# Expert FFN input modulation moved from GpSimd row arithmetic to ScalarE after the gather and transpose

A Trainium2 kernel in raw Bass, reviewed for correctness before it was run.

## The reference

~~~python
import math
import jax
import jax.numpy as jnp
from jax import lax
import numpy as np
D_MODEL = 1024
BATCH = 1
SEQ = 128
DEPTH = 1
DEC_BATCH = 1
DEC_SEQ = 512
PAST_LEN = 128
GRID_W = 64
HEAD_DIM = 64
NA_HEADS = D_MODEL // (2 * HEAD_DIM)
DIFF_HEADS = D_MODEL // (4 * HEAD_DIM)
NA_WIDTH = NA_HEADS * HEAD_DIM
DIFF_WIDTH = DIFF_HEADS * 2 * HEAD_DIM
MIX_WIDTH = NA_WIDTH + DIFF_WIDTH
QKV_WIDTH = 3 * NA_WIDTH + 3 * DIFF_WIDTH
NA_WIN_H = 8
NA_WIN_W = 16
N_EXPERTS = 16
EC_CAPACITY_FACTOR = 2
D_FF = int(math.ceil(8 * D_MODEL / 3 / 128)) * 128
ROPE_THETA = 10000.0
Q_BLOCK = 128
NORM_EPS = 1e-5
NEG_INF = -1e30
DEEPNORM_ALPHA = (2.0 * DEPTH) ** 0.25
DEEPNORM_BETA = (8.0 * DEPTH) ** -0.25
kernel_name = "hybrid_na_diffattn_ec_moe_dit_step"
def _layer_norm(x, g, b):
    xf = x.astype(jnp.float32)
    mu = jnp.mean(xf, axis=-1, keepdims=True)
    var = jnp.mean(jnp.square(xf - mu), axis=-1, keepdims=True)
    return ((xf - mu) * lax.rsqrt(var + NORM_EPS)).astype(x.dtype) * g + b
def _rms_norm(x, g):
    xf = x.astype(jnp.float32)
    return (xf * lax.rsqrt(jnp.mean(xf * xf, axis=-1, keepdims=True) + NORM_EPS)).astype(x.dtype) * g
def _modulation(cvec, w_ada, b_ada):
    m = jax.nn.silu(cvec) @ w_ada + b_ada
    return jnp.split(m[..., None, :], 6, axis=-1)
def _axial_rope(n_tokens):
    t = jnp.arange(n_tokens)
    row = (t // GRID_W).astype(jnp.float32)
    col = (t % GRID_W).astype(jnp.float32)
    half = HEAD_DIM // 2
    inv = ROPE_THETA ** (-jnp.arange(0, half, 2, dtype=jnp.float32) / half)
    ang_r = row[:, None] * inv[None, :]
    ang_c = col[:, None] * inv[None, :]
    ang = jnp.concatenate([ang_r, ang_r, ang_c, ang_c], axis=-1)
    return jnp.cos(ang), jnp.sin(ang)
def _rot_half(x):
    x1, x2 = jnp.split(x, 2, axis=-1)
    return jnp.concatenate([-x2, x1], axis=-1)
def _apply_rope(x, cos, sin):
    xr, xc = jnp.split(x, 2, axis=-1)
    rot = jnp.concatenate([_rot_half(xr), _rot_half(xc)], axis=-1)
    return x * cos.astype(x.dtype) + rot * sin.astype(x.dtype)
def _project(h, w_in):
    b, s, _ = h.shape
    qkv = h @ w_in
    cuts = [NA_WIDTH, 2 * NA_WIDTH, 3 * NA_WIDTH,
            3 * NA_WIDTH + DIFF_WIDTH, 3 * NA_WIDTH + 2 * DIFF_WIDTH]
    na_q, na_k, na_v, df_q, df_k, df_v = jnp.split(qkv, cuts, axis=-1)
    def na_heads(t):
        return t.reshape(b, s, NA_HEADS, HEAD_DIM).transpose(0, 2, 1, 3)
    def diff_qk(t):
        return t.reshape(b, s, DIFF_HEADS, 2, HEAD_DIM).transpose(0, 2, 3, 1, 4)
    df_v = df_v.reshape(b, s, DIFF_HEADS, 2 * HEAD_DIM).transpose(0, 2, 1, 3)
    return na_heads(na_q), na_heads(na_k), na_heads(na_v), diff_qk(df_q), diff_qk(df_k), df_v
def _dense_attention(q, k, v):
    b, h, sq, d = q.shape
    nblk = sq // Q_BLOCK
    qb = q.reshape(b, h, nblk, Q_BLOCK, d).transpose(2, 0, 1, 3, 4)
    def block(qblk):
        s = jnp.einsum("bhqd,bhkd->bhqk", qblk, k, preferred_element_type=jnp.float32) * (d ** -0.5)
        p = jax.nn.softmax(s, axis=-1).astype(v.dtype)
        return jnp.einsum("bhqk,bhkd->bhqd", p, v)
    o = lax.map(block, qb)
    return o.transpose(1, 2, 0, 3, 4).reshape(b, h, sq, d)
def _diff_attention(q, k, v, lam):
    b, h, _, sq, d = q.shape
    nblk = sq // Q_BLOCK
    qb = q.reshape(b, h, 2, nblk, Q_BLOCK, d).transpose(3, 0, 1, 2, 4, 5)
    def block(qblk):
        s = jnp.einsum("bhmqd,bhmkd->bhmqk", qblk, k, preferred_element_type=jnp.float32) * (d ** -0.5)
        p = jax.nn.softmax(s, axis=-1)
        a = (p[:, :, 0] - lam * p[:, :, 1]).astype(v.dtype)
        return jnp.einsum("bhqk,bhke->bhqe", a, v)
    o = lax.map(block, qb)
    return o.transpose(1, 2, 0, 3, 4).reshape(b, h, sq, 2 * d)
def _neighbourhood_attention(q, k, v, k_ctx, v_ctx, rpb):
    b, h, s, d = q.shape
    rows = s // GRID_W
    kh = min(NA_WIN_H, rows)
    kw = NA_WIN_W
    r = jnp.arange(rows)
    w = jnp.arange(GRID_W)
    r0 = jnp.clip(r - kh // 2, 0, rows - kh)
    band_rows = r0[:, None] + jnp.arange(kh)[None, :]
    c0 = jnp.clip(w - kw // 2, 0, GRID_W - kw)
    in_win = (w[None, :] >= c0[:, None]) & (w[None, :] < c0[:, None] + kw)
    row_off = band_rows - r[:, None] + (NA_WIN_H - 1)
    col_off = jnp.clip(w[None, :] - w[:, None], -(kw - 1), kw - 1) + (NA_WIN_W - 1)
    bias = rpb[:, row_off[:, None, :, None], col_off[None, :, None, :]]
    qg = q.reshape(b, h, rows, GRID_W, d)
    kg = k.reshape(b, h, rows, GRID_W, d)[:, :, band_rows]
    vg = v.reshape(b, h, rows, GRID_W, d)[:, :, band_rows]
    scale = d ** -0.5
    s_loc = jnp.einsum("bhrwd,bhrijd->bhrwij", qg, kg, preferred_element_type=jnp.float32) * scale
    s_loc = s_loc + bias[None].astype(jnp.float32)
    s_loc = jnp.where(in_win[None, None, None, :, None, :], s_loc, NEG_INF)
    s_ctx = jnp.einsum("bhrwd,bhld->bhrwl", qg, k_ctx, preferred_element_type=jnp.float32) * scale
    n_loc = kh * GRID_W
    s_all = jnp.concatenate([s_loc.reshape(b, h, rows, GRID_W, n_loc), s_ctx], axis=-1)
    p = jax.nn.softmax(s_all, axis=-1).astype(v.dtype)
    p_loc = p[..., :n_loc].reshape(b, h, rows, GRID_W, kh, GRID_W)
    p_ctx = p[..., n_loc:]
    o = (jnp.einsum("bhrwij,bhrijd->bhrwd", p_loc, vg)
         + jnp.einsum("bhrwl,bhld->bhrwd", p_ctx, v_ctx))
    return o.reshape(b, h, s, d)
def _merge_heads(na_o, df_o, subln_g, lambda_init, w_out):
    b, _, s, _ = na_o.shape
    df_o = _rms_norm(df_o, subln_g) * (1.0 - lambda_init)
    o = jnp.concatenate([na_o.transpose(0, 2, 1, 3).reshape(b, s, NA_WIDTH),
                         df_o.transpose(0, 2, 1, 3).reshape(b, s, DIFF_WIDTH)], axis=-1)
    return o @ w_out
def _context_attention(h, w_in, w_out, lam, lambda_init, subln_g):
    na_q, na_k, na_v, df_q, df_k, df_v = _project(h, w_in)
    na_o = _dense_attention(na_q, na_k, na_v)
    df_o = _diff_attention(df_q, df_k, df_v, lam)
    out = _merge_heads(na_o, df_o, subln_g, lambda_init, w_out)
    return out, na_k, na_v, df_k, df_v
def _latent_attention(h, ck_na, cv_na, ck_df, cv_df, w_in, w_out, rpb, lam, lambda_init, subln_g):
    s = h.shape[1]
    na_q, na_k, na_v, df_q, df_k, df_v = _project(h, w_in)
    cos, sin = _axial_rope(s)
    df_q = _apply_rope(df_q, cos, sin)
    df_k = _apply_rope(df_k, cos, sin)
    na_o = _neighbourhood_attention(na_q, na_k, na_v, ck_na, cv_na, rpb)
    df_o = _diff_attention(df_q,
                           jnp.concatenate([ck_df, df_k], axis=3),
                           jnp.concatenate([cv_df, df_v], axis=2), lam)
    return _merge_heads(na_o, df_o, subln_g, lambda_init, w_out)
def _expert_choice_ffn(h, w_router, w_gate, w_up, w_down):
    b, n, d = h.shape
    cap = EC_CAPACITY_FACTOR * n // N_EXPERTS
    aff = jax.nn.softmax(jnp.einsum("bnd,de->bne", h, w_router,
                                    preferred_element_type=jnp.float32), axis=-1)
    g, idx = lax.top_k(jnp.swapaxes(aff, 1, 2), cap)
    xs = jax.vmap(lambda hb, ib: hb[ib])(h, idx)
    a = jnp.einsum("becd,edf->becf", xs, w_gate)
    u = jnp.einsum("becd,edf->becf", xs, w_up)
    y = jnp.einsum("becf,efd->becd", jax.nn.silu(a) * u, w_down) * g[..., None].astype(h.dtype)
    return jax.vmap(lambda yb, ib: jnp.zeros((n, d), h.dtype).at[ib.reshape(-1)].add(yb.reshape(-1, d)))(y, idx)
def setup_inputs(seed: int = 0) -> dict:
    key = jax.random.key(seed)
    ks = jax.random.split(key, 26)
    f32 = jnp.float32
    nrm = lambda k, shape: jax.random.normal(k, shape, f32)
    nrel_h, nrel_w = 2 * NA_WIN_H - 1, 2 * NA_WIN_W - 1
    return {
        "x_prompt": nrm(ks[0], (BATCH, SEQ, D_MODEL)),
        "x_sample": nrm(ks[1], (DEC_BATCH, DEC_SEQ, D_MODEL)),
        "cache_na_k": nrm(ks[2], (DEC_BATCH, DEPTH, NA_HEADS, PAST_LEN, HEAD_DIM)),
        "cache_na_v": nrm(ks[3], (DEC_BATCH, DEPTH, NA_HEADS, PAST_LEN, HEAD_DIM)),
        "cache_diff_k": nrm(ks[4], (DEC_BATCH, DEPTH, DIFF_HEADS, 2, PAST_LEN, HEAD_DIM)),
        "cache_diff_v": nrm(ks[5], (DEC_BATCH, DEPTH, DIFF_HEADS, PAST_LEN, 2 * HEAD_DIM)),
        "c": nrm(ks[6], (DEC_BATCH, D_MODEL)),
        "c_ctx": nrm(ks[7], (D_MODEL,)),
        "w_ada": nrm(ks[8], (DEPTH, D_MODEL, 6 * D_MODEL)) * (0.5 * D_MODEL ** -0.5),
        "b_ada": nrm(ks[9], (DEPTH, 6 * D_MODEL)) * 0.01,
        "w_in": nrm(ks[10], (DEPTH, D_MODEL, QKV_WIDTH)) * D_MODEL ** -0.5,
        "w_out": nrm(ks[11], (DEPTH, MIX_WIDTH, D_MODEL)) * (MIX_WIDTH ** -0.5 * DEEPNORM_BETA),
        "na_rel_bias": nrm(ks[12], (DEPTH, NA_HEADS, nrel_h, nrel_w)) * 0.1,
        "lambda_q1": nrm(ks[13], (DEPTH, HEAD_DIM)) * 0.1,
        "lambda_k1": nrm(ks[14], (DEPTH, HEAD_DIM)) * 0.1,
        "lambda_q2": nrm(ks[15], (DEPTH, HEAD_DIM)) * 0.1,
        "lambda_k2": nrm(ks[16], (DEPTH, HEAD_DIM)) * 0.1,
        "subln_g": 1.0 + 0.01 * nrm(ks[17], (DEPTH, 2 * HEAD_DIM)),
        "ln1_g": 1.0 + 0.01 * nrm(ks[18], (DEPTH, D_MODEL)),
        "ln1_b": 0.01 * nrm(ks[19], (DEPTH, D_MODEL)),
        "ln2_g": 1.0 + 0.01 * nrm(ks[20], (DEPTH, D_MODEL)),
        "ln2_b": 0.01 * nrm(ks[21], (DEPTH, D_MODEL)),
        "w_router": nrm(ks[22], (DEPTH, D_MODEL, N_EXPERTS)) * D_MODEL ** -0.5,
        "w_gate": nrm(ks[23], (DEPTH, N_EXPERTS, D_MODEL, D_FF)) * D_MODEL ** -0.5,
        "w_up": nrm(ks[24], (DEPTH, N_EXPERTS, D_MODEL, D_FF)) * D_MODEL ** -0.5,
        "w_down": nrm(ks[25], (DEPTH, N_EXPERTS, D_FF, D_MODEL)) * (D_FF ** -0.5 * DEEPNORM_BETA),
    }
def reference(x_prompt, x_sample, cache_na_k, cache_na_v, cache_diff_k, cache_diff_v, c, c_ctx,
              w_ada, b_ada, w_in, w_out, na_rel_bias, lambda_q1, lambda_k1, lambda_q2, lambda_k2,
              subln_g, ln1_g, ln1_b, ln2_g, ln2_b, w_router, w_gate, w_up, w_down):
    xp = x_prompt
    xs = x_sample
    na_k_list, na_v_list, df_k_list, df_v_list = [], [], [], []
    for l in range(DEPTH):
        lambda_init = 0.8 - 0.6 * math.exp(-0.3 * l)
        lam = (jnp.exp(jnp.sum((lambda_q1[l] * lambda_k1[l]).astype(jnp.float32)))
               - jnp.exp(jnp.sum((lambda_q2[l] * lambda_k2[l]).astype(jnp.float32)))
               + lambda_init)
        sh1, sc1, g1, sh2, sc2, g2 = _modulation(c_ctx, w_ada[l], b_ada[l])
        a, nk, nv, dk, dv = _context_attention(xp * (1.0 + sc1) + sh1, w_in[l], w_out[l],
                                               lam, lambda_init, subln_g[l])
        xp = _layer_norm(DEEPNORM_ALPHA * xp + g1 * a, ln1_g[l], ln1_b[l])
        f = _expert_choice_ffn(xp * (1.0 + sc2) + sh2, w_router[l], w_gate[l], w_up[l], w_down[l])
        xp = _layer_norm(DEEPNORM_ALPHA * xp + g2 * f, ln2_g[l], ln2_b[l])
        na_k_list.append(nk)
        na_v_list.append(nv)
        df_k_list.append(dk)
        df_v_list.append(dv)
        sh1, sc1, g1, sh2, sc2, g2 = _modulation(c, w_ada[l], b_ada[l])
        a = _latent_attention(xs * (1.0 + sc1) + sh1, cache_na_k[:, l], cache_na_v[:, l],
                              cache_diff_k[:, l], cache_diff_v[:, l], w_in[l], w_out[l],
                              na_rel_bias[l], lam, lambda_init, subln_g[l])
        xs = _layer_norm(DEEPNORM_ALPHA * xs + g1 * a, ln1_g[l], ln1_b[l])
        f = _expert_choice_ffn(xs * (1.0 + sc2) + sh2, w_router[l], w_gate[l], w_up[l], w_down[l])
        xs = _layer_norm(DEEPNORM_ALPHA * xs + g2 * f, ln2_g[l], ln2_b[l])
    new_na_k = jnp.stack(na_k_list, axis=1)
    new_na_v = jnp.stack(na_v_list, axis=1)
    new_diff_k = jnp.stack(df_k_list, axis=1)
    new_diff_v = jnp.stack(df_v_list, axis=1)
    return (xp, xs, new_na_k, new_na_v, new_diff_k, new_diff_v)
_drawn_inputs = setup_inputs
def setup_inputs(seed=0):
    import zlib
    import numpy as np
    out = dict(_drawn_inputs(seed))
    spreads = {}
    factors = {'cache_na_k': 8.0,
     'cache_na_v': 7.101,
     'cache_diff_k': 5.381,
     'cache_diff_v': 4.487,
     'b_ada': 4.227,
     'na_rel_bias': 64.0,
     'lambda_q1': 8.0,
     'lambda_k1': 200.0,
     'lambda_q2': 8.0,
     'lambda_k2': 8.0,
     'subln_g': 192.188,
     'ln1_g': 5.6,
     'ln1_b': 17.691,
     'ln2_g': 188.074,
     'ln2_b': 187.682}
    for name, (base, spread) in spreads.items():
        noise = np.random.default_rng([zlib.crc32(name.encode()), seed]).standard_normal(out[name].shape)
        drawn = base * np.exp(spread * noise) if base else spread * noise
        out[name] = jnp.asarray(drawn.astype(out[name].dtype))
    for name, factor in factors.items():
        out[name] = (out[name] * factor).astype(out[name].dtype)
    return out
~~~

## The kernel before

This version passed the check below.

Parts that the change does not touch are left out, as marked.

~~~python
import math
from contextlib import ExitStack
import numpy as np
import concourse.bass as bass
from concourse import mybir
from concourse.alu_op_type import AluOpType as ALU
F32 = mybir.dt.float32
F32R = mybir.dt.float32r
U32 = mybir.dt.uint32
ACT = mybir.ActivationFunctionType
AX_X = mybir.AxisListType.X
P = 128
D = 1024
KT = D // P
HALF_K = KT // 2
CTX = 128
LAT = 512
TOK = CTX + LAT
TT = TOK // P
GRID = 64
ROWS = LAT // GRID
HD = 64
GROUPS = 4
WIN_H, WIN_W = 8, 16
TILE_COLS = P // ROWS
KEY_COLS = 2 * TILE_COLS
NEAR = KEY_COLS * ROWS
NAK = NEAR + CTX
KEY_COL0 = (0, 8, 24, 32)
KINDS = (0, 1, 1, 2)
SHIFTS = (0, -8, -16)
HEADS = 2 * GROUPS
E = 16
CAP_L = 2 * LAT // E
CAP_C = 2 * CTX // E
CAP = CAP_L + CAP_C
STREAM = 96
SPLITS = 4
FF = 2816
FT = FF // P
CW = 2048
FPC = 2
NC_F = FT // FPC
RING = 6
ADA_CHUNKS = 24
OUT_CHUNKS = 4
FIRST_EXPERT_CHUNK = ADA_CHUNKS + OUT_CHUNKS
PIECES = 3 * NC_F
EXPERT_CHUNKS = E * PIECES
ALPHA = 2.0 ** 0.25
EPS = 1e-5
LAMBDA_INIT = 0.8 - 0.6 * math.exp(-0.3 * 0)
SCALE = HD ** -0.5
FAR = 1e30
class Tally:
    def __init__(self, sem):
        self.sem, self.k = sem, 0
def build(nc, a):
    ctx = ExitStack()
    with ctx:
        def sem(name):
            return ctx.enter_context(nc.semaphore(name))
        ring = ctx.enter_context(nc.sbuf_tensor("ring", [P, RING, CW], F32))
        ps = ctx.enter_context(nc.psum_tensor("ps", [P, 8, 512], F32))
        mod_rows = nc.dram_tensor("mod_rows", [6, 2, D], F32, kind="Internal").ap()
        x1_rows = nc.dram_tensor("x1_rows", [TOK, D], F32, kind="Internal").ap()
        acc_rows = nc.dram_tensor("acc_rows", [TOK, D], F32, kind="Internal").ap()
        places = [ctx]
        count = [0]
        def take(n, dtype=F32):
            count[0] += 1
            return places[-1].enter_context(nc.sbuf_tensor(f"place{count[0]}", [P, n], dtype))[:, :]
        ident = take(P)
        gT = take(E)
        idxT = take(E, U32)
        bnst = take(12).rearrange("p (a c) -> p a c", a=2)
        bnag = take(4)
        places.append(ctx.enter_context(ExitStack()))
        modT = take(6 * KT * 2).rearrange("p (m k v) -> p m k v", m=6, k=KT)
        wroute = take(KT * E).rearrange("p (k e) -> p k e", k=KT)
        subg = take(P)
        lam_s = take(8)
        silu_c = take(2 * KT).rearrange("p (k v) -> p k v", k=KT)
        badaT = take(6 * KT).rearrange("p (m k) -> p m k", m=6)
        UNITS = TT * GROUPS
        stat = take(UNITS * 4).rearrange("p (u c) -> p u c", c=4)
        total = take(UNITS * 4).rearrange("p (u c) -> p u c", c=4)
        rec = take(UNITS * 4).rearrange("p (u c) -> p u c", c=4)
        rms = take(3 * 20).rearrange("p (c n) -> p c n", c=3)
        xT = take(KT * TOK).rearrange("p (k t) -> p k t", k=KT)
        O = xT.rearrange("p k t -> p (k t)").rearrange("p (t d) -> p t d", t=TT)
        places.append(ctx.enter_context(ExitStack()))
        qna, qdf = (take(GROUPS * TOK).rearrange("p (i t) -> p i t", i=GROUPS) for _ in range(2))
        kna, kdf = (take(GROUPS * (TOK + CTX)).rearrange("p (i t) -> p i t", i=GROUPS) for _ in range(2))
        V = take((TT + 1) * GROUPS * 256).rearrange("p (t i n) -> p t i n", t=TT + 1, i=GROUPS)
        VS = take(3 * GROUPS * P).rearrange("p (t i n) -> p t i n", t=3, i=GROUPS)
        places.append(ctx.enter_context(ExitStack()))
        win = take(3 * CW).rearrange("p (s k n) -> p s k n", s=3, k=KT)
        cosT = take(LAT)
        sinT = take(LAT)
# ... lines 101 to 127 left out
        def layer_norm(eng, x, var_sem, std_sem, t):
            for c in range(2):
                chain(eng.bn_stats(bnst[:, c, :], x[:, c * 512:(c + 1) * 512]))
            chain(eng.bn_aggr(bnag[:, 0:2], bnst))
            eng.tensor_scalar(bnag[:, 1:2], bnag[:, 1:2], EPS, None, ALU.add).then_inc(var_sem, 1)
            eng.wait_ge(std_sem, t + 1)
            chain(eng.reciprocal(bnag[:, 3:4], bnag[:, 2:3]))
            chain(eng.tensor_scalar(x, x, bnag[:, 0:1], bnag[:, 3:4], ALU.subtract, ALU.mult))
        silu_w = rtmp.rearrange("p b n -> p (b n)")[:, 0:KT * STREAM].rearrange("p (k v) -> p k v", k=KT)
        lam_in = kout[:, 0, :].rearrange("p (m d) -> p m d", m=4)
# ... lines 138 to 150 left out
        CONSTS = [(ident, "ident"), (rotM, "rotM"), (cosT, "cosT"), (sinT, "sinT"),
                  (silu_c, "cvecs"), (badaT, "b_ada"), (wroute, "w_router")]
        n_const = len(CONSTS) + 2
        with nc.Block() as block:
            @block.sync
            def _(eng):
                for dst, name in CONSTS:
                    eng.dma_start(dst, a[name]).then_inc(const_landed, 16)
                eng.dma_start(lam_in, a["lambdas"].partition_broadcast(P)).then_inc(const_landed, 16)
                eng.dma_start(subg, a["subln_g"].partition_broadcast(P)).then_inc(const_landed, 16)
                for n in range(RING):
                    issue(eng, n)
# ... lines 163 to 170 left out
            def _(eng):
# ... lines 172 to 176 left out
                for k in range(0, KT, 2):
                    for v, t0, t1 in ((0, 0, CTX), (1, CTX, TOK)):
                        eng.activation(xT[:, k, t0:t1], xT[:, k, t0:t1], ACT.Identity,
                                       bias=modT[:, 0, k, v:v + 1], scale=modT[:, 1, k, v:v + 1]
                                       ).then_inc(h_done, 1)
            @block.tensor
# ... lines 183 to 196 left out
            def _(eng):
                eng.wait_ge(const_landed, 16 * n_const)
                eng.memset(silu_w.rearrange("p k v -> p (k v)"), 0.0).then_inc(wide_zero, 1)
                for m in range(2):
                    chain(eng.tensor_tensor_reduce(lam_tmp, lam_in[:, 2 * m, :], lam_in[:, 2 * m + 1, :], 1.0, 0.0,
                                                   ALU.mult, ALU.add, lam_s[:, m:m + 1]))
                flat, b_flat = modT.rearrange("p m k v -> p (m k) v"), badaT.rearrange("p m k -> p (m k)")
                for n in range(ADA_CHUNKS):
                    eng.wait_ge(chunk_used, n + 1)
                    src = ps[:, 4 + n % 4, 0:2 * STREAM].rearrange("p (j c) -> p j c", j=2)[:, :, 0:2]
                    eng.tensor_tensor(flat[:, 2 * n:2 * n + 2, :], src,
                                      b_flat[:, 2 * n:2 * n + 2].unsqueeze(2).broadcast_to([P, 2, 2]), ALU.add
                                      ).then_inc(ada_added, 1)
                eng.wait_ge(ada_added, ADA_CHUNKS)
                for m in (1, 4):
                    ins = eng.tensor_scalar(modT[:, m], modT[:, m], 1.0, None, ALU.add)
                    if m == 1:
                        chain(ins)
# ... lines 215 to 217 left out
                for k in range(1, KT, 2):
                    for v, t0, t1 in ((0, 0, CTX), (1, CTX, TOK)):
                        eng.tensor_scalar(xT[:, k, t0:t1], xT[:, k, t0:t1], modT[:, 1, k, v:v + 1],
                                          modT[:, 0, k, v:v + 1], ALU.mult, ALU.add).then_inc(h_done, 1)
        cache_landed = sem("cache_landed")
        qk_ready = sem("qk_ready")
# ... lines 224 to 236 left out
        with nc.Block() as block:
# ... lines 238 to 259 left out
            def _(eng):
                eng.wait_ge(rows_copied, 1)
                eng.dma_start(mod_rows.rearrange("m v (k p) -> (m v k) p", p=P), mod_r[0:12 * KT]).then_inc(rows_stored, 16)
                for i in range(GROUPS):
                    eng.wait_ge(v_copied, (i + 1) * TT)
# ... lines 265 to 312 left out
            def _(eng):
# ... lines 314 to 316 left out
                for i in range(GROUPS):
                    for g, (dst, sc) in enumerate(((qna, -SCALE), (kna, 1.0), (qdf, SCALE), (kdf, 1.0))):
# ... lines 319 to 321 left out
                        eng.activation(dst[:, i, CTX:TOK], ps[:, b, :], ACT.Copy, scale=sc)
                        eng.activation(dst[:, i, 0:CTX], ps[:, b + 1, 0:CTX], ACT.Copy, scale=sc).then_inc(qk_copied, 1)
                    eng.wait_ge(kctx_ready, i + 1)
                    if i >= 2:
                        eng.wait_ge(k_stored[i % 2], 16 * (i // 2))
                    eng.activation(kout[:, i % 2, :], ps[:, 6, 0:256], ACT.Copy).then_inc(kctx_copied, 1)
            @block.vector
            def _(eng):
# ... lines 330 to 340 left out
                for i in range(GROUPS):
                    for t in range(3):
                        copy_values(i, t)
                    for n, x in enumerate((qdf, kdf)):
                        eng.wait_ge(rot_ready, 2 * i + n + 1)
                        lat = x[:, i, CTX:TOK]
                        tmp = rtmp[:, n, :]
                        eng.tensor_tensor(tmp, ps[:, 6 + n, :], sinT, ALU.mult).then_inc(rot_read, 1)
                        chain(eng.tensor_tensor(lat, lat, cosT, ALU.mult))
                        eng.wait_ge(rot_read, 2 * i + n + 1)
                        eng.tensor_tensor(lat, lat, tmp, ALU.add).then_inc(rope_done, 1)
                    for t in range(3, TT):
                        copy_values(i, t)
# ... lines 354 to 356 left out
        PT = take(11 * P).rearrange("p (c n) -> p c n", c=11)
# ... lines 358 to 371 left out
        O = region[:, 0:2 * D].rearrange("p (b d) -> p b d", b=2)
        OT = region[:, 2 * D:3 * D].rearrange("p (k t) -> p k t", k=KT)
# ... lines 374 to 409 left out
        ORDER = (1, 2, 3, 4, 0)
        O_BANK, WIDE_BANK = 6, 7
        PARTS = ((0, 0, NAK), (1, NAK, 2 * NAK), (2, 2 * NAK, 2 * NAK + TOK), (3, 2 * NAK + TOK, 2 * NAK + 2 * TOK))
        STEPS = GROUPS * TT + 13
# ... lines 414 to 429 left out
        for k in range(STEPS):
# ... lines 431 to 437 left out
            for name, lag in (("a", 11), ("h0", 2), ("h1", 3), ("r", 9)):
                if at(k, lag) is not None:
                    wide_no[name, at(k, lag)] = len(wide_no)
        def token_rows(rows, t):
            if t == 0:
                return rows[0:CTX]
            return rows[CTX:].rearrange("(r w) d -> w r d", w=GRID)[(t - 1) * TILE_COLS:t * TILE_COLS]
        with nc.Block() as block:
            @block.sync
            def _(eng):
# ... lines 448 to 458 left out
                for u in range(3):
                    load_tab(u)
                eng.dma_start(G1, mod_rows[2, 1].partition_broadcast(P)).then_inc(g1_landed[0], 16)
                eng.dma_start(lnG, a["ln1_g"].partition_broadcast(P)).then_inc(ln_landed, 16)
                eng.dma_start(lnB, a["ln1_b"].partition_broadcast(P)).then_inc(ln_landed, 16)
                for s in range(3):
                    load_x(s)
                for k in range(STEPS):
# ... lines 467 to 470 left out
                    if at(k, 6) == TT - 2:
                        eng.wait_ge(wide_read, wide_no["h1", TT - 2] + 1)
                        eng.dma_start(G1, mod_rows[2, 0].partition_broadcast(P)).then_inc(g1_landed[1], 16)
                    if at(k, 4) == TT - 1:
                        for n in range(ADA_CHUNKS + RING, ADA_CHUNKS + RING + OUT_CHUNKS):
                            issue(eng, n)
            @block.gpsimd
            def _(eng):
# ... lines 479 to 488 left out
                for k in range(STEPS):
# ... lines 490 to 492 left out
                    if s is not None:
                        x = x1[:, s % 3, :]
                        eng.wait_ge(ln_landed, 32)
                        eng.wait_ge(norm_done, s + 1)
                        eng.tensor_tensor(x, x, lnG, ALU.mult).then_inc(x1_gained, 1)
                        eng.wait_ge(x1_gained, s + 1)
                        eng.tensor_tensor(x, x, lnB, ALU.add).then_inc(x1_done, 1)
                        eng.wait_ge(x1_done, s + 1)
                        eng.dma_start(token_rows(x1_rows, ORDER[s]), x).then_inc(x1_stored, 16)
                    s = at(k, 8)
                    if s is not None:
                        x = x1[:, s % 3, :]
                        eng.wait_ge(x1_stored, 16 * (s + 1))
                        eng.wait_ge(t_ready, turn_no["x", s, 1] + 1)
                        eng.tensor_scalar(x, x, ALPHA, None, ALU.mult).then_inc(x1_scaled, 1)
                        eng.wait_ge(x1_scaled, s + 1)
                        eng.dma_start(token_rows(acc_rows, ORDER[s]), x).then_inc(acc_stored[s % 3], 16)
# ... lines 510 to 512 left out
            def _(eng):
# ... lines 514 to 583 left out
                def wide_bank(use):
                    if wide_no[use]:
                        eng.wait_ge(wide_read, wide_no[use])
                def project(s, half, ks):
                    if ks[0] == 0:
                        eng.wait_ge(t_copied, turn_no["o", s, 1] + 1)
# ... lines 590 to 647 left out
            def _(eng):
# ... lines 649 to 654 left out
                def copy_p(u, n):
# ... lines 656 to 661 left out
                    eng.activation(PT[:, c0:c0 + cs, :].rearrange("p c n -> p (c n)"), ps[:, 4 + use % 2, 0:cs * P],
                                   ACT.Copy).then_inc(t_copied, 1)
                for k in range(STEPS):
                    before, now = 1 <= k <= UNITS, k < UNITS
# ... lines 666 to 683 left out
                    if s is not None:
                        if s >= 1:
                            eng.wait_ge(half_ready, 2 * s)
                        for half in range(2):
                            use = turn_no["o", s, half]
                            eng.wait_ge(t_ready, use + 1)
                            eng.activation(OT[:, 4 * half:4 * half + 4, :].rearrange("p k t -> p (k t)"),
                                           ps[:, 4 + use % 2, :], ACT.Copy).then_inc(t_copied, 1)
                    s = at(k, 5)
                    if s is not None:
# ... lines 694 to 714 left out
            def _(eng):
                def maxima(u):
# ... lines 717 to 719 left out
                    for m in range(2):
                        src, out = columns(m, t), stat[:, u, m:m + 1]
                        if t:
                            eng.wait_ge(tab_done, u + 1)
                            eng.tensor_tensor_reduce(src, src, tabs[:, u % 3, m, :], 1.0, 3e38, ALU.add, ALU.min,
                                                     out).then_inc(max_done, 1)
                        else:
# ... lines 727 to 732 left out
                def combine(u):
                    t, i = unit(u)
                    eng.wait_ge(p_done, 4 * u + 4)
                    chain(eng.reciprocal(rec[:, u, :], total[:, u, :]))
                    chain(eng.tensor_scalar(rec[:, u, 3:4], rec[:, u, 3:4], total[:, u, 2:3], lam_s[:, 4:5], ALU.mult, ALU.mult))
                    eng.scalar_tensor_tensor(out=probs(u, 2, t), in0=probs(u, 3, t), scalar=rec[:, u, 3:4],
                                             in1=probs(u, 2, t), op0=ALU.mult, op1=ALU.add).then_inc(a_done, 1)
                def outputs(u):
                    t, i = unit(u)
# ... lines 742 to 746 left out
                    for m in range(2):
                        c0 = i * P + m * HD
                        eng.tensor_scalar(O[:, s % 2, c0:c0 + HD], src[:, m * HD:(m + 1) * HD], rec[:, u, m:m + 1], None,
                                          ALU.mult)
                    eng.tensor_scalar(O[:, s % 2, LAT + i * P:LAT + (i + 1) * P], src[:, P:2 * P], rec[:, u, 2:3], None,
                                      ALU.mult).then_inc(o_done, 1)
                def heads(s, h):
                    return O[:, s % 2, LAT + h * P:LAT + (h + 1) * P]
                def squares(s):
                    eng.wait_ge(o_done, GROUPS * (s + 1))
                    for h in range(GROUPS):
                        ins = eng.tensor_tensor_reduce(scr[:, 0:P], heads(s, h), heads(s, h), 1.0 / P, EPS, ALU.mult, ALU.add,
                                                       rms[:, 0, 4 * s + h:4 * s + h + 1])
                        if h < GROUPS - 1:
                            chain(ins)
                    ins.then_inc(rms_sq, 1)
                def scale_heads(s):
                    eng.wait_ge(rms_rt, s + 1)
                    chain(eng.reciprocal(rms[:, 2, 4 * s:4 * s + 4], rms[:, 1, 4 * s:4 * s + 4]))
                    for h in range(GROUPS):
                        ins = eng.scalar_tensor_tensor(out=heads(s, h), in0=heads(s, h),
                                                       scalar=rms[:, 2, 4 * s + h:4 * s + h + 1], in1=subg,
                                                       op0=ALU.mult, op1=ALU.mult)
                    ins.then_inc(o_scaled, 1)
                def gated(s, half):
# ... lines 772 to 778 left out
                    else:
                        eng.wait_ge(chunk_used, ADA_CHUNKS + 2 * half + 2)
                    eng.tensor_tensor(scr, ps[:, WIDE_BANK, :], G1[:, cols], ALU.mult).then_inc(wide_read, 1)
                    eng.wait_ge(x_landed[s % 3], 16 * (s // 3 + 1))
                    eng.wait_ge(wide_read, wide_no[f"h{half}", s] + 1)
                    chain(eng.scalar_tensor_tensor(out=x, in0=x, scalar=ALPHA, in1=scr, op0=ALU.mult, op1=ALU.add))
                def moments(s):
                    x = x1[:, s % 3, :]
                    for c in range(2):
                        chain(eng.bn_stats(bnst[:, c, :], x[:, c * 512:(c + 1) * 512]))
                    chain(eng.bn_aggr(bnag[:, 0:2], bnst))
                    eng.tensor_scalar(bnag[:, 1:2], bnag[:, 1:2], EPS, None, ALU.add).then_inc(var_ready, 1)
                def normalise(s):
                    x = x1[:, s % 3, :]
                    eng.wait_ge(std_ready, s + 1)
                    chain(eng.reciprocal(bnag[:, 3:4], bnag[:, 2:3]))
                    eng.tensor_scalar(x, x, bnag[:, 0:1], bnag[:, 3:4], ALU.subtract, ALU.mult).then_inc(norm_done, 1)
                def shift_logits(s):
                    t = ORDER[s]
# ... lines 798 to 801 left out
                def share(s):
                    t = ORDER[s]
                    eng.wait_ge(aff_exp, s + 1)
                    chain(eng.reciprocal(asum[:, t:t + 1], asum[:, t:t + 1]))
                    eng.tensor_scalar(aff[:, t, :], aff[:, t, :], asum[:, t:t + 1], None, ALU.mult).then_inc(aff_done, 1)
                def keep_shares(s):
                    t = ORDER[s]
# ... lines 809 to 817 left out
                    eng.wait_ge(wide_read, wide_no["a", s] + 1)
                def pick(t0, t1, s0):
                    w = affT[0:E, t0:t1]
                    chain(eng.max(best[0:E, s0:s0 + 8], w))
                    chain(eng.max_index(spot[0:E, s0:s0 + 8], best[0:E, s0:s0 + 8], w))
                    chain(eng.match_replace(w, best[0:E, s0:s0 + 8], w, -1.0))
                chain(eng.tensor_scalar(subg, subg, 1.0 - LAMBDA_INIT, None, ALU.mult))
                picked = 0
                for k in range(STEPS):
# ... lines 827 to 845 left out
                        share(at(k, 10))
                    if at(k, 11) is not None:
                        keep_shares(at(k, 11))
                    if any(at(k - r, 11) == TT - 2 for r in range(4)):
                        for r in range(picked, picked + 2):
                            pick(CTX, TOK, 8 * r)
                        picked += 2
                for r in range(picked, CAP_L // 8):
                    pick(CTX, TOK, 8 * r)
                for r in range(CAP_C // 8):
                    pick(0, CTX, CAP_L + 8 * r)
                eng.tensor_scalar(spotF[0:E, 0:CAP_L], spot[0:E, 0:CAP_L], float(CTX), None, ALU.add)
                eng.tensor_copy(spotF[0:E, CAP_L:CAP], spot[0:E, CAP_L:CAP]).then_inc(spot_done, 1)
                eng.wait_ge(slots_turned, 1)
                chain(eng.tensor_copy(gT[0:CAP], ps[0:CAP, WIDE_BANK, 0:E]))
                chain(eng.tensor_copy(idxT[0:CAP], ps[0:CAP, WIDE_BANK, E:2 * E]))
        places.pop().close()
        places.pop().close()
        places.pop().close()
        lnG = take(D)
        lnB = take(D)
        sc2_rows, sh2_rows, g2_rows = (take(D) for _ in range(3))
        wH, wL = (take(SPLITS * CW, F32R).rearrange("p (b n) -> p b n", b=SPLITS) for _ in range(2))
        xH, xL = (take(2 * KT * CAP, F32R).rearrange("p (e k s) -> p e k s", e=2, k=KT) for _ in range(2))
        hH, hL = (take(FT * CAP, F32R).rearrange("p (f s) -> p f s", f=FT) for _ in range(2))
        Xg = take(2 * D).rearrange("p (b d) -> p b d", b=2)
        Ysb = take(2 * D).rearrange("p (b d) -> p b d", b=2)
        hid = take(2 * 256).rearrange("p (b n) -> p b n", b=2)
        sg = take(2 * 256).rearrange("p (b n) -> p b n", b=2)
        facc = take(TT * D).rearrange("p (t d) -> p t d", t=TT)
        rows_landed = sem("rows_landed")
        ln2_landed = sem("ln2_landed")
        x_gathered = sem("x_gathered")
        x_scaled = sem("x_scaled")
        x_moved = sem("x_moved")
        x_turned = sem("x_turned")
        xh_done = sem("xh_done")
        xsplit_done = sem("xsplit_done")
        wh_done = sem("wh_done")
        piece_used = sem("piece_used")
        silu_ready = sem("silu_ready")
        h_ready = sem("h_ready")
        ht_ready = sem("ht_ready")
        hh_done = sem("hh_done")
        hsplit_done = sem("hsplit_done")
        y_copied = sem("y_copied")
        y_scaled = sem("y_scaled")
        y_added = sem("y_added")
        var2_ready = sem("var2_ready")
        std2_ready = sem("std2_ready")
        f_landed = [sem(f"f_landed{t}") for t in range(TT)]
        y_done = sem("y_done")
        stored = sem("stored")
        UP_BANKS = (0, 1, 2)
        TURN_BANKS = (3, 6)
        X_BANK = 7
        LAST = 2 * NC_F
        def each_piece():
            for e in range(E):
                for p in range(PIECES):
                    yield e, p, e * PIECES + p
        with nc.Block() as block:
            @block.sync
            def _(eng):
                for rows, m in ((sc2_rows, 4), (sh2_rows, 3), (g2_rows, 5)):
                    eng.dma_start(rows[0:CAP_L], mod_rows[m, 1].partition_broadcast(CAP_L)).then_inc(rows_landed, 16)
                    eng.dma_start(rows[CAP_L:CAP], mod_rows[m, 0].partition_broadcast(CAP_C)).then_inc(rows_landed, 16)
                eng.dma_start(lnG, a["ln2_g"].partition_broadcast(P)).then_inc(ln2_landed, 16)
                eng.dma_start(lnB, a["ln2_b"].partition_broadcast(P)).then_inc(ln2_landed, 16)
                for n in range(ADA_CHUNKS + RING + OUT_CHUNKS, FIRST_EXPERT_CHUNK + EXPERT_CHUNKS):
                    issue(eng, n)
                eng.wait_ge(y_added, 16 * E)
                for t in range(TT):
                    eng.dma_start(facc[:, t, :], acc_rows[t * P:(t + 1) * P]).then_inc(f_landed[t], 16)
                for t in range(TT):
                    eng.wait_ge(y_done, t + 1)
                    eng.dma_start(a["y"][t], facc[:, t, :]).then_inc(stored, 16)
                eng.wait_ge(stored, 16 * TT)
            @block.gpsimd
            def _(eng):
                def fetch(e):
                    if e >= 2:
                        eng.wait_ge(x_turned, 2 * (e - 1))
                    eng.indirect_dma_start(Xg[0:CAP, e % 2, :], None, x1_rows,
                                           bass.IndirectOffsetOnAxis(idxT[0:CAP, e:e + 1], 0)).then_inc(x_gathered, 16)
                    eng.wait_ge(x_gathered, 16 * (e + 1))
                    x = Xg[0:CAP, e % 2, :]
                    eng.wait_ge(rows_landed, 16 * 6)
                    eng.tensor_tensor(x, x, sc2_rows[0:CAP], ALU.mult).then_inc(x_scaled, 1)
                    eng.wait_ge(x_scaled, e + 1)
                    eng.tensor_tensor(x, x, sh2_rows[0:CAP], ALU.add).then_inc(x_moved, 1)
                fetch(0)
                fetch(1)
                for e in range(E):
                    eng.wait_ge(y_copied, e + 1)
                    y = Ysb[0:CAP, e % 2, :]
                    eng.tensor_tensor(y, y, g2_rows[0:CAP], ALU.mult).then_inc(y_scaled, 1)
                    eng.wait_ge(y_scaled, e + 1)
                    if e >= 1:
                        eng.wait_ge(y_added, 16 * e)
                    eng.indirect_dma_start(acc_rows, bass.IndirectOffsetOnAxis(idxT[0:CAP, e:e + 1], 0), y, None,
                                           compute_op=ALU.add).then_inc(y_added, 16)
                    if e + 2 < E:
                        fetch(e + 2)
            @block.tensor
            def _(eng):
                def turn_x(e, half):
                    eng.wait_ge(x_moved, e + 1)
                    if e or half:
                        eng.wait_ge(xsplit_done, 2 * e + half)
                    for k in range(HALF_K):
                        kk = half * HALF_K + k
                        mm = eng.transpose(ps[:, X_BANK, k * CAP:(k + 1) * CAP], Xg[0:CAP, e % 2, kk * P:(kk + 1) * P],
                                           ident[0:CAP, 0:CAP])
                    mm.then_inc(x_turned, 1)
                def turn_h(Q):
                    eng.wait_ge(h_ready, Q + 1)
                    if Q >= 2:
                        eng.wait_ge(hsplit_done, Q - 1)
                    for f in range(FPC):
                        mm = eng.transpose(ps[:, TURN_BANKS[Q % 2], f * P:f * P + CAP],
                                           hid[0:CAP, Q % 2, f * P:(f + 1) * P], ident[0:CAP, 0:CAP])
                    mm.then_inc(ht_ready, 1)
                turn_x(0, 0)
                turn_x(0, 1)
                for e, p, n in each_piece():
                    b = n % SPLITS
                    if p < LAST:
                        q, half = p // 2, p % 2
                        Q = e * NC_F + q
                        if half == 0 and Q >= 3:
                            eng.wait_ge(h_ready, Q - 2)
                        if p < 2:
                            eng.wait_ge(xsplit_done, 2 * e + half + 1)
                        out = ps[0:CAP, UP_BANKS[Q % 3], :]
                        eng.wait_ge(wh_done, n + 1)
                        for k in range(HALF_K):
                            kk = half * HALF_K + k
                            w = wH[:, b, k * 512:(k + 1) * 512]
                            eng.matmul(out, xH[:, e % 2, kk, :], w, start=(kk == 0), stop=False)
                            eng.matmul(out, xL[:, e % 2, kk, :], w, start=False, stop=False)
                        eng.wait_ge(chunk_used, FIRST_EXPERT_CHUNK + n + 1)
                        for k in range(HALF_K):
                            kk = half * HALF_K + k
                            mm = eng.matmul(out, xH[:, e % 2, kk, :], wL[:, b, k * 512:(k + 1) * 512],
                                            start=False, stop=(kk == KT - 1))
                    else:
                        c = p - LAST
# ... lines 994 to 998 left out
                            for d in range(2):
                                w = wH[:, b, f * D + d * 512:f * D + (d + 1) * 512]
                                out = ps[0:CAP, 4 + d, :]
                                eng.matmul(out, hH[:, c * FPC + f, :], w, start=(c == 0 and f == 0), stop=False)
                                eng.matmul(out, hL[:, c * FPC + f, :], w, start=False, stop=False)
                        eng.wait_ge(chunk_used, FIRST_EXPERT_CHUNK + n + 1)
                        for f in range(FPC):
                            for d in range(2):
                                mm = eng.matmul(ps[0:CAP, 4 + d, :], hH[:, c * FPC + f, :],
                                                wL[:, b, f * D + d * 512:f * D + (d + 1) * 512],
                                                start=False, stop=(c == NC_F - 1 and f == FPC - 1))
                    mm.then_inc(piece_used, 1)
                    if p % 2 == 0 and 4 <= p <= LAST + 2:
                        turn_h(e * NC_F + (p - 4) // 2)
                    if e + 1 < E and p in (LAST + 1, LAST + 5):
                        turn_x(e + 1, (p - LAST - 1) // 4)
            @block.scalar
            def _(eng):
                def split_x(H):
                    eng.wait_ge(x_turned, H + 1)
                    e, half = H // 2, H % 2
                    eng.activation(xH[:, e % 2, half * HALF_K:(half + 1) * HALF_K, :].rearrange("p k s -> p (k s)"),
                                   ps[:, X_BANK, 0:HALF_K * CAP], ACT.Copy).then_inc(xh_done, 1)
                def leave_y(e):
                    eng.wait_ge(piece_used, (e + 1) * PIECES)
                    if e >= 2:
                        eng.wait_ge(y_added, 16 * (e - 1))
                    eng.activation(Ysb[0:CAP, e % 2, :], ps[0:CAP, 4:6, :].rearrange("p b n -> p (b n)"), ACT.Copy,
                                   scale=gT[0:CAP, e:e + 1]).then_inc(y_copied, 1)
                split_x(0)
                split_x(1)
                for e, p, n in each_piece():
                    arrived(eng, FIRST_EXPERT_CHUNK + n)
                    if n >= SPLITS:
                        eng.wait_ge(piece_used, n - SPLITS + 1)
                    eng.activation(wH[:, n % SPLITS, :], ring[:, (FIRST_EXPERT_CHUNK + n) % RING, :], ACT.Copy
                                   ).then_inc(wh_done, 1)
                    if p % 2 == 1 and 5 <= p <= LAST + 3:
                        q = (p - 5) // 2
                        Q = e * NC_F + q
                        eng.wait_ge(piece_used, e * PIECES + 2 * q + 2)
                        if Q >= 2:
                            eng.wait_ge(h_ready, Q - 1)
                        eng.activation(sg[0:CAP, Q % 2, :], ps[0:CAP, UP_BANKS[Q % 3], 0:256], ACT.Silu
                                       ).then_inc(silu_ready, 1)
                    if p % 2 == 0 and 8 <= p <= LAST + 6:
                        q = (p - 8) // 2
                        Q = e * NC_F + q
                        eng.wait_ge(ht_ready, Q + 1)
                        src = ps[:, TURN_BANKS[Q % 2], 0:256].rearrange("p (f s) -> p f s", f=FPC)
                        eng.activation(hH[:, q * FPC:(q + 1) * FPC, :], src[:, :, 0:CAP], ACT.Copy).then_inc(hh_done, 1)
                    if e + 1 < E and p in (LAST + 5, LAST + 9):
                        split_x(2 * (e + 1) + (p - LAST - 5) // 4)
                    if e >= 1 and p == 3:
                        leave_y(e - 1)
                leave_y(E - 1)
                for t in range(TT):
                    eng.wait_ge(var2_ready, t + 1)
                    eng.activation(bnag[:, 2:3], bnag[:, 1:2], ACT.Sqrt).then_inc(std2_ready, 1)
            @block.vector
            def _(eng):
                def split_x(H):
                    eng.wait_ge(xh_done, H + 1)
                    e, half = H // 2, H % 2
                    ks = slice(half * HALF_K, (half + 1) * HALF_K)
                    eng.tensor_tensor(xL[:, e % 2, ks, :].rearrange("p k s -> p (k s)"), ps[:, X_BANK, 0:HALF_K * CAP],
                                      xH[:, e % 2, ks, :].rearrange("p k s -> p (k s)").bitcast(F32), ALU.subtract
                                      ).then_inc(xsplit_done, 1)
                split_x(0)
                split_x(1)
                for e, p, n in each_piece():
                    eng.wait_ge(wh_done, n + 1)
                    eng.tensor_tensor(wL[:, n % SPLITS, :], ring[:, (FIRST_EXPERT_CHUNK + n) % RING, :],
                                      wH[:, n % SPLITS, :].bitcast(F32), ALU.subtract).then_inc(chunk_used, 1)
                    if p % 2 == 1 and 5 <= p <= LAST + 3:
                        Q = e * NC_F + (p - 5) // 2
                        eng.wait_ge(silu_ready, Q + 1)
                        if Q >= 2:
                            eng.wait_ge(ht_ready, Q - 1)
                        eng.tensor_tensor(hid[0:CAP, Q % 2, :], sg[0:CAP, Q % 2, :],
                                          ps[0:CAP, UP_BANKS[Q % 3], 256:512], ALU.mult).then_inc(h_ready, 1)
                    if p % 2 == 0 and 8 <= p <= LAST + 6:
                        q = (p - 8) // 2
                        Q = e * NC_F + q
                        eng.wait_ge(hh_done, Q + 1)
                        src = ps[:, TURN_BANKS[Q % 2], 0:256].rearrange("p (f s) -> p f s", f=FPC)
                        eng.tensor_tensor(hL[:, q * FPC:(q + 1) * FPC, :], src[:, :, 0:CAP],
# ... lines 1086 to 1090 left out
                for t in range(TT):
                    f = facc[:, t, :]
                    eng.wait_ge(f_landed[t], 16)
                    layer_norm(eng, f, var2_ready, std2_ready, t)
                    chain(eng.tensor_tensor(f, f, lnG, ALU.mult))
                    eng.tensor_tensor(f, f, lnB, ALU.add).then_inc(y_done, 1)
def by_column(t):
    return t.reshape((ROWS, GRID) + t.shape[1:]).swapaxes(0, 1).reshape(t.shape)
# ... lines 1099 to 1139 left out
def kernel(**inputs):
# ... lines 1141 to 1159 left out
    arrays.update({
# ... lines 1161 to 1164 left out
        "w_ada": rows_to_chunks(x["w_ada"][0], 256).reshape(ADA_CHUNKS, P, CW),
        "w_out": x["w_out"][0].reshape(2, HALF_K, P, 2, 512).transpose(3, 0, 2, 1, 4).reshape(OUT_CHUNKS, P, CW),
        "w_in": w_in,
        "w_exp": w_exp,
# ... lines 1169 to 1178 left out
    for name, value in arrays.items():
        value = np.ascontiguousarray(value)
        feed[f"in_{name}"] = value
        aps[name] = nc.dram_tensor(f"in_{name}", value.shape, mybir.dt.from_np(value.dtype), kind="ExternalInput").ap()
    for name, shape in (("y", (TT, P, D)), ("k_new", (GROUPS, CTX, 256)), ("v_new", (GROUPS, CTX, 256))):
        aps[name] = nc.dram_tensor(f"out_{name}", shape, F32, kind="ExternalOutput").ap()
# ... lines 1185 to 1195 left out
~~~

## The change

The shift and scale of the expert inputs used to run on GpSimd, row by row, with two broadcast row buffers and two full-width elementwise passes per expert. The new version gathers raw rows and transposes them at once. ScalarE then applies scale and shift as per-partition operands from `modT` while it moves the transposed block out of PSUM into a small buffer `X32`. `modT` is kept alive through the expert phase, `sc2_rows` and `sh2_rows` go away, and GpSimd is left with the gathers, the output gate and the scatter-add.

~~~diff
--- before.py
+++ after.py
@@ -74,10 +74,10 @@
         gT = take(E)
         idxT = take(E, U32)
         bnst = take(12).rearrange("p (a c) -> p a c", a=2)
         bnag = take(4)
+        modT = take(6 * KT * 2).rearrange("p (m k v) -> p m k v", m=6, k=KT)
         places.append(ctx.enter_context(ExitStack()))
-        modT = take(6 * KT * 2).rearrange("p (m k v) -> p m k v", m=6, k=KT)
         wroute = take(KT * E).rearrange("p (k e) -> p k e", k=KT)
         subg = take(P)
         lam_s = take(8)
         silu_c = take(2 * KT).rearrange("p (k v) -> p k v", k=KT)
@@ -863,9 +863,10 @@
         places.pop().close()
         places.pop().close()
         lnG = take(D)
         lnB = take(D)
-        sc2_rows, sh2_rows, g2_rows = (take(D) for _ in range(3))
+        g2_rows = take(D)
+        X32 = take(HALF_K * CAP).rearrange("p (k s) -> p k s", k=HALF_K)
         wH, wL = (take(SPLITS * CW, F32R).rearrange("p (b n) -> p b n", b=SPLITS) for _ in range(2))
         xH, xL = (take(2 * KT * CAP, F32R).rearrange("p (e k s) -> p e k s", e=2, k=KT) for _ in range(2))
         hH, hL = (take(FT * CAP, F32R).rearrange("p (f s) -> p f s", f=FT) for _ in range(2))
         Xg = take(2 * D).rearrange("p (b d) -> p b d", b=2)
@@ -875,9 +876,8 @@
         facc = take(TT * D).rearrange("p (t d) -> p t d", t=TT)
         rows_landed = sem("rows_landed")
         ln2_landed = sem("ln2_landed")
         x_gathered = sem("x_gathered")
-        x_scaled = sem("x_scaled")
         x_moved = sem("x_moved")
         x_turned = sem("x_turned")
         xh_done = sem("xh_done")
         xsplit_done = sem("xsplit_done")
@@ -906,11 +906,10 @@
                     yield e, p, e * PIECES + p
         with nc.Block() as block:
             @block.sync
             def _(eng):
-                for rows, m in ((sc2_rows, 4), (sh2_rows, 3), (g2_rows, 5)):
-                    eng.dma_start(rows[0:CAP_L], mod_rows[m, 1].partition_broadcast(CAP_L)).then_inc(rows_landed, 16)
-                    eng.dma_start(rows[CAP_L:CAP], mod_rows[m, 0].partition_broadcast(CAP_C)).then_inc(rows_landed, 16)
+                eng.dma_start(g2_rows[0:CAP_L], mod_rows[5, 1].partition_broadcast(CAP_L)).then_inc(rows_landed, 16)
+                eng.dma_start(g2_rows[CAP_L:CAP], mod_rows[5, 0].partition_broadcast(CAP_C)).then_inc(rows_landed, 16)
                 eng.dma_start(lnG, a["ln2_g"].partition_broadcast(P)).then_inc(ln2_landed, 16)
                 eng.dma_start(lnB, a["ln2_b"].partition_broadcast(P)).then_inc(ln2_landed, 16)
                 for n in range(ADA_CHUNKS + RING + OUT_CHUNKS, FIRST_EXPERT_CHUNK + EXPERT_CHUNKS):
                     issue(eng, n)
@@ -927,19 +926,14 @@
                     if e >= 2:
                         eng.wait_ge(x_turned, 2 * (e - 1))
                     eng.indirect_dma_start(Xg[0:CAP, e % 2, :], None, x1_rows,
                                            bass.IndirectOffsetOnAxis(idxT[0:CAP, e:e + 1], 0)).then_inc(x_gathered, 16)
-                    eng.wait_ge(x_gathered, 16 * (e + 1))
-                    x = Xg[0:CAP, e % 2, :]
-                    eng.wait_ge(rows_landed, 16 * 6)
-                    eng.tensor_tensor(x, x, sc2_rows[0:CAP], ALU.mult).then_inc(x_scaled, 1)
-                    eng.wait_ge(x_scaled, e + 1)
-                    eng.tensor_tensor(x, x, sh2_rows[0:CAP], ALU.add).then_inc(x_moved, 1)
                 fetch(0)
                 fetch(1)
                 for e in range(E):
                     eng.wait_ge(y_copied, e + 1)
                     y = Ysb[0:CAP, e % 2, :]
+                    eng.wait_ge(rows_landed, 32)
                     eng.tensor_tensor(y, y, g2_rows[0:CAP], ALU.mult).then_inc(y_scaled, 1)
                     eng.wait_ge(y_scaled, e + 1)
                     if e >= 1:
                         eng.wait_ge(y_added, 16 * e)
@@ -949,9 +943,9 @@
                         fetch(e + 2)
             @block.tensor
             def _(eng):
                 def turn_x(e, half):
-                    eng.wait_ge(x_moved, e + 1)
+                    eng.wait_ge(x_gathered, 16 * (e + 1))
                     if e or half:
                         eng.wait_ge(xsplit_done, 2 * e + half)
                     for k in range(HALF_K):
                         kk = half * HALF_K + k
@@ -1016,10 +1010,18 @@
             def _(eng):
                 def split_x(H):
                     eng.wait_ge(x_turned, H + 1)
                     e, half = H // 2, H % 2
+                    if H:
+                        eng.wait_ge(xsplit_done, H)
+                    for k in range(HALF_K):
+                        kk = half * HALF_K + k
+                        for v, s0, s1 in ((1, 0, CAP_L), (0, CAP_L, CAP)):
+                            eng.activation(X32[:, k, s0:s1], ps[:, X_BANK, k * CAP + s0:k * CAP + s1], ACT.Identity,
+                                           bias=modT[:, 3, kk, v:v + 1], scale=modT[:, 4, kk, v:v + 1]).then_inc(x_moved, 1)
+                    eng.wait_ge(x_moved, 2 * HALF_K * (H + 1))
                     eng.activation(xH[:, e % 2, half * HALF_K:(half + 1) * HALF_K, :].rearrange("p k s -> p (k s)"),
-                                   ps[:, X_BANK, 0:HALF_K * CAP], ACT.Copy).then_inc(xh_done, 1)
+                                   X32.rearrange("p k s -> p (k s)"), ACT.Copy).then_inc(xh_done, 1)
                 def leave_y(e):
                     eng.wait_ge(piece_used, (e + 1) * PIECES)
                     if e >= 2:
                         eng.wait_ge(y_added, 16 * (e - 1))
@@ -1060,9 +1062,9 @@
                 def split_x(H):
                     eng.wait_ge(xh_done, H + 1)
                     e, half = H // 2, H % 2
                     ks = slice(half * HALF_K, (half + 1) * HALF_K)
-                    eng.tensor_tensor(xL[:, e % 2, ks, :].rearrange("p k s -> p (k s)"), ps[:, X_BANK, 0:HALF_K * CAP],
+                    eng.tensor_tensor(xL[:, e % 2, ks, :].rearrange("p k s -> p (k s)"), X32.rearrange("p k s -> p (k s)"),
                                       xH[:, e % 2, ks, :].rearrange("p k s -> p (k s)").bitcast(F32), ALU.subtract
                                       ).then_inc(xsplit_done, 1)
                 split_x(0)
                 split_x(1)
~~~

## The check

The check is the build for the chip, then a run in the instruction-level simulator with its race detector on. The run must end, and the outputs must be finite and agree with the reference within bounds. The ways it can end:

A. it passes
B. a data race: two accesses to the same memory (SBUF, PSUM or DRAM) that nothing orders, a PSUM bank conflict among them
C. a semaphore race: a wait that different increments can meet, or an increment or clear that is not ordered with a wait and can change what the wait sees
D. deadlock or hang: instructions wait on each other for ever, whether the build finds the cycle, the simulator stops, or the run times out
E. NaN or inf turns up in an output or on the way
F. wrong values: finite, but they differ from the reference by more than the check allows
G. a read of memory that was never written or still holds another tile's data, or an access out of bounds
H. the build refuses the kernel: no space, an operand or instruction that the hardware rules do not allow, or a check of the builder such as low-precision accumulation
I. the chip stops the program with an error

## The review, before the run

**Lifetime and indexing of `modT`.** It is now taken on the outermost stack, before `places.append`, so the three `places.pop().close()` calls leave it allocated. The first block adds 1.0 to m = 1 and m = 4, so `modT[:, 4]` is 1 + sc2 and `modT[:, 3]` is sh2. Slots 0..63 use v = 1 and slots 64..79 use v = 0. That matches the removed row loads, which used `mod_rows[m, 1]` for `CAP_L` rows and `mod_rows[m, 0]` for the rest. Partition p of block kk is feature kk·128 + p, as in the `xT` modulation. Safe.

**Space.** Two 4 KiB row buffers per partition leave. `X32` adds 4·80·4 = 1280 bytes, and `modT` adds 384 bytes to the last phase. Safe.

**`X32`.** ScalarE writes it in eight activations per half. It waits `x_moved` at `2 * HALF_K * (H + 1)` = 8(H+1), which matches exactly, before its own Copy reads `X32`. VectorE reads it after `xh_done` H+1. The rewrite for H waits `xsplit_done` H, so the earlier reader has finished. Safe.

**PSUM bank 7.** PE writes half H after `xsplit_done` ≥ H. That follows `xh_done`, which follows all eight `x_moved` increments of the previous half. VectorE no longer reads this bank. No conflict found.

**Deadlock.** The added `xsplit_done` wait asks nothing new, because `x_turned` H+1 already requires PE to have passed the same count. For H = 0 it is skipped. Safe.

**Operands and numerics.** `ACT.Identity` with pointer scale and bias is already used on `xT`. The two SBUF inputs of the VectorE subtract both start at partition 0. The high/low split now subtracts `xH` from the same `X32` that was rounded. Safe.

**`rows_landed`.** Two loads and a wait for 32, the whole total. Safe.

**`Xg` reuse.** `fetch(e)` for e ≥ 2 waits `x_turned` 2(e−1), so both halves of expert e−2 have been read. Safe.

**`x_gathered`, the least trusted place.** Before, `fetch` issued the gather and then ran `eng.wait_ge(x_gathered, 16 * (e + 1))` on GpSimd. Only one gather was therefore in flight, and PE waited on the compute semaphore `x_moved`.

That wait has gone. GpSimd now issues `fetch(0)` and `fetch(1)` back to back, because the only wait inside `fetch` starts at e = 2. Both gathers add 16 to the one semaphore `x_gathered`. Meanwhile PE's `turn_x(0, 0)` waits for `16 * (e + 1)` = 16.

The final count is 32, and 16 of it can be any mix: eight from gather 0 with eight from gather 1, for example. The Trainium skill's DMA page says a transfer's 16 is separate +1 writes from engines that finish independently. It says two in-flight transfers sharing a semaphore can pass an intermediate wait early, and it asks for one semaphore per in-flight slot. Being issued on one queue does not cure this.

PE could thus transpose `Xg[0:CAP, 0, :]` while gather 0 is still writing it. Nothing else orders the two: GpSimd's next wait is `y_copied`, far downstream.

Elsewhere the code splits semaphores where several transfers are out and a partial count is awaited: `x_landed[s % 3]`, `k_stored[i % 2]`, `f_landed[t]`. Where it shares one, as in `const_landed` and `ln_landed`, the waits shown are for the full total.

Later trips are clean. `fetch(e + 2)` follows `y_copied` e+1. That comes from `leave_y(e)` at p = 3 of expert e+1, after `split_x` of both halves of expert e+1, so gather e+1 has landed. Only the first pair overlaps, and that suffices for a detector that checks which increments can satisfy a wait.

The residual doubt is whether the detector treats two gathers from one queue as ordered, or reports the `Xg` read as a data race first.

A 0.12, B 0.08, C 0.74, D 0.01, E 0.01, F 0.02, G 0.01, H 0.01, I 0.00.

Forecast: C.

## The result

The version failed with a semaphore race.

~~~text
SemaphoreRace: PE (I-4986) waits for semaphore $181 x_gathered >= 16, which can be met by Pool (I-4796) (incremented it to 16) and also by Pool (I-4799) (incremented it to 32): on hardware the wait may pass after either.
~~~

## The repair

A later version passed the same check. Against the failing version:

~~~diff
--- before.py
+++ after.py
@@ -870,19 +870,19 @@
         xH, xL = (take(2 * KT * CAP, F32R).rearrange("p (e k s) -> p e k s", e=2, k=KT) for _ in range(2))
         hH, hL = (take(FT * CAP, F32R).rearrange("p (f s) -> p f s", f=FT) for _ in range(2))
         Xg = take(2 * D).rearrange("p (b d) -> p b d", b=2)
         Ysb = take(2 * D).rearrange("p (b d) -> p b d", b=2)
         hid = take(2 * 256).rearrange("p (b n) -> p b n", b=2)
         sg = take(2 * 256).rearrange("p (b n) -> p b n", b=2)
         facc = take(TT * D).rearrange("p (t d) -> p t d", t=TT)
         rows_landed = sem("rows_landed")
         ln2_landed = sem("ln2_landed")
-        x_gathered = sem("x_gathered")
+        x_gathered = [sem(f"x_gathered{b}") for b in range(2)]
         x_moved = sem("x_moved")
         x_turned = sem("x_turned")
         xh_done = sem("xh_done")
         xsplit_done = sem("xsplit_done")
         wh_done = sem("wh_done")
         piece_used = sem("piece_used")
         silu_ready = sem("silu_ready")
         h_ready = sem("h_ready")
         ht_ready = sem("ht_ready")
@@ -920,37 +920,37 @@
                     eng.wait_ge(y_done, t + 1)
                     eng.dma_start(a["y"][t], facc[:, t, :]).then_inc(stored, 16)
                 eng.wait_ge(stored, 16 * TT)
             @block.gpsimd
             def _(eng):
                 def fetch(e):
                     if e >= 2:
                         eng.wait_ge(x_turned, 2 * (e - 1))
                     eng.indirect_dma_start(Xg[0:CAP, e % 2, :], None, x1_rows,
-                                           bass.IndirectOffsetOnAxis(idxT[0:CAP, e:e + 1], 0)).then_inc(x_gathered, 16)
+                                           bass.IndirectOffsetOnAxis(idxT[0:CAP, e:e + 1], 0)).then_inc(x_gathered[e % 2], 16)
                 fetch(0)
                 fetch(1)
                 for e in range(E):
                     eng.wait_ge(y_copied, e + 1)
                     y = Ysb[0:CAP, e % 2, :]
                     eng.wait_ge(rows_landed, 32)
                     eng.tensor_tensor(y, y, g2_rows[0:CAP], ALU.mult).then_inc(y_scaled, 1)
                     eng.wait_ge(y_scaled, e + 1)
                     if e >= 1:
                         eng.wait_ge(y_added, 16 * e)
                     eng.indirect_dma_start(acc_rows, bass.IndirectOffsetOnAxis(idxT[0:CAP, e:e + 1], 0), y, None,
                                            compute_op=ALU.add).then_inc(y_added, 16)
                     if e + 2 < E:
                         fetch(e + 2)
             @block.tensor
             def _(eng):
                 def turn_x(e, half):
-                    eng.wait_ge(x_gathered, 16 * (e + 1))
+                    eng.wait_ge(x_gathered[e % 2], 16 * (e // 2 + 1))
                     if e or half:
                         eng.wait_ge(xsplit_done, 2 * e + half)
                     for k in range(HALF_K):
                         kk = half * HALF_K + k
                         mm = eng.transpose(ps[:, X_BANK, k * CAP:(k + 1) * CAP], Xg[0:CAP, e % 2, kk * P:(kk + 1) * P],
                                            ident[0:CAP, 0:CAP])
                     mm.then_inc(x_turned, 1)
                 def turn_h(Q):
                     eng.wait_ge(h_ready, Q + 1)
~~~

## Why

The fault lies in the fetch path, in three places that must be read together. The change deletes `eng.wait_ge(x_gathered, 16 * (e + 1))` from `fetch`. It leaves every gather on one semaphore, `.then_inc(x_gathered, 16)`. It also makes PE wait on that semaphore directly, with `eng.wait_ge(x_gathered, 16 * (e + 1))` in `turn_x`.

Before the change, GpSimd issued gather 0, waited for 16, issued two elementwise passes, and only then issued gather 1. For the gathered rows PE waited only on `x_moved`. The deleted wait did two jobs: it protected the `Xg` rows for the multiply, and it kept the next gather from starting. The change replaces the first job and loses the second.

After the change, `fetch(0)` and `fetch(1)` contain nothing that waits, since `eng.wait_ge(x_turned, 2 * (e - 1))` begins at e = 2. Both gathers can be in flight at once, and their full increments total 32. PE's wait for e = 0 is for 16.

Only the gathers increment `x_gathered`, each by 16. So the Pool instruction that "incremented it to 16" is the first counted and the one that "incremented it to 32" is the second. These are the gathers of experts 0 and 1. The count 16 may be a mixture of the two, for example ten from gather 0 and six from gather 1. Then `turn_x` transposes `Xg[0:CAP, 0, :]` before gather 0 has finished.

The same block shows a shared semaphore used safely. `y_added` is awaited at partial counts, but GpSimd waits `eng.wait_ge(y_added, 16 * e)` before it issues scatter e, so one scatter is out at a time.

The repair declares two semaphores, `[sem(f"x_gathered{b}") for b in range(2)]`. Each gather increments `x_gathered[e % 2]`, and PE waits for `16 * (e // 2 + 1)`. The three edits belong together. Expert e is gather number e // 2 + 1 on its semaphore, so the count is exact.

It is a cure. Gathers 0 and 1 can no longer fill each other's count. Gather e, for e ≥ 2, shares its semaphore with gather e−2. `fetch(e)` waits until `x_turned` reaches 2(e−1), which comes only after PE has passed both waits for expert e−2. So at most one gather per semaphore is in flight against a pending wait, and the two gathers may still overlap. Restoring the wait inside `fetch` would also serialise them; not run.

The repair leaves `X32`, the longer life of `modT`, the ScalarE modulation, `x_moved` and `rows_landed` untouched. The repaired version passed, so none of these makes the check fail.

The message does not say which of `turn_x(0, 0)` and `turn_x(0, 1)` holds I-4986, since both wait for 16. It also does not show that any stale byte was read in the simulated run.

## On a chip

Harm on a chip is real in principle. The Trainium skill's DMA page says the engines of a transfer post their increments separately, and it reports stale reads on trn2 when two in-flight transfers shared one semaphore. Here PE could transpose unfinished rows of `Xg` for expert 0 and give wrong values; this kernel's own chip behaviour was not run.

## The review in hindsight

The review was right in letter and in place. The deciding step was asking what the deleted wait had also been doing: "Only one gather was therefore in flight". It then counted that both gathers add 16 to one semaphore while PE waits for 16.

It also narrowed the exposure to the first pair by following `y_copied` back through `leave_y` and `split_x`. The values 16 and 32 in the message agree with that.

One sentence is too broad. It says that where the code shares a semaphore, "the waits shown are for the full total". `y_added` is a single semaphore awaited at partial counts by GpSimd and ScalarE. It is safe because GpSimd lets only one scatter out at a time. That example would have made the rule plainer: transfers on a shared semaphore cannot mix their increments while the issuer waits for each one's full count before it issues the next, and the change removed that wait. The forecast did not depend on the sentence.

## What to carry to other kernels

When a change deletes a wait between DMA issues, ask whether it also kept a second transfer from starting. Then list every transfer that can be in flight on the same semaphore and compare the total with each wait. Where two or more can be in flight at once, a wait below that total may be met by a mixture of increments, so give each in-flight buffer its own semaphore. Check as well that a buffer's next transfer is issued only after a wait for its previous one's full count has passed and the reads of the buffer have finished.
